# A change to a kernel

A Trainium2 kernel in Tile. Each change is traced through the code before it is run; then its result is given, and at the end why.

## The inputs

From the reference program:

~~~python
D_MODEL = 2048
BATCH = 1
SEQ = 512
DEPTH = 1
DEC_BATCH = 8
DEC_SEQ = 4
PAST_LEN = 4096
PAGE_SIZE = 128
D_MIX = D_MODEL
W_A = D_MIX // 2
W_B = D_MIX - W_A
HGRN_EXPAND = 128
H_A = W_A // HGRN_EXPAND
DK = HGRN_EXPAND
DV = W_A // H_A
CONV_W = 3
N_META = 16
CHUNK = 64
EPS = 1e-6
F_FLOOR = 1e-30
SPLITS = (W_A, W_A, W_A, W_A, W_B, W_B, W_B, W_B)
D_IN = sum(SPLITS)
kernel_name = "hymba_hgrn2_shortconv_decode_step"
_drawn_inputs = setup_inputs
def setup_inputs(seed: int = 0) -> dict:
    key = jax.random.key(seed)
    ks = jax.random.split(key, 12)
    f32 = jnp.float32
    return {
        "x_prompt": jax.random.normal(ks[0], (BATCH, SEQ, D_MODEL), f32),
        "x_sample": jax.random.normal(ks[1], (DEC_BATCH, DEC_SEQ, D_MODEL), f32),
        "state_hgrn": 0.5 * jax.random.normal(ks[2], (DEPTH, DEC_BATCH, H_A, DK, DV), f32),
        "state_conv": jax.random.normal(ks[3], (DEPTH, DEC_BATCH, CONV_W - 1, W_B), f32),
        "meta_tokens": jax.random.normal(ks[4], (N_META, D_MODEL), f32),
        "w_in": jax.random.normal(ks[5], (DEPTH, D_MODEL, D_IN), f32) * D_MODEL ** -0.5,
        "conv_w": jax.random.normal(ks[6], (DEPTH, CONV_W, W_B), f32) * CONV_W ** -0.5,
        "lb_param": 0.5 * jax.random.normal(ks[7], (DEPTH, H_A * DK), f32),
        "hgrn_norm_w": 1.0 + 0.02 * jax.random.normal(ks[8], (DEPTH, DV), f32),
        "w_out": jax.random.normal(ks[9], (DEPTH, D_MIX, D_MODEL), f32) * D_MIX ** -0.5,
        "pre_norm_w": 1.0 + 0.02 * jax.random.normal(ks[10], (DEPTH, D_MODEL), f32),
        "post_norm_w": 1.0 + 0.02 * jax.random.normal(ks[11], (DEPTH, D_MODEL), f32),
    }
def setup_inputs(seed=0):
    import zlib
    import numpy as np
    out = dict(_drawn_inputs(seed))
    spreads = {}
    factors = {}
    for name, (base, spread) in spreads.items():
        noise = np.random.default_rng([zlib.crc32(name.encode()), seed]).standard_normal(out[name].shape)
        drawn = base * np.exp(spread * noise) if base else spread * noise
        out[name] = __import__('jax').numpy.asarray(drawn.astype(out[name].dtype))
    for name, factor in factors.items():
        out[name] = (out[name] * factor).astype(out[name].dtype)
    return out
~~~

## The kernel

This version passes the check below.

~~~python
from contextlib import ExitStack
import concourse.bass as bass
import concourse.tile as tile
from concourse import mybir
from concourse.masks import make_identity
from concourse._compat import with_exitstack
F32 = mybir.dt.float32
F32R = mybir.dt.float32r
I32 = mybir.dt.int32
U8 = mybir.dt.uint8
AF = mybir.ActivationFunctionType
ALU = mybir.AluOpType
PSUM = bass.MemoryType.PSUM
P = 128
D = 2048
KT = D // P
SEQ = 512
NM = 16
NB = 8
TS = 4
NS = NB * TS
H = 8
LS = NM
L0 = NM + NS
TOK = NM + NS + SEQ
NOUT = NS + SEQ
HALF = L0 + SEQ // 2
W = SEQ // 2
MS = SEQ
EPS = 1e-6
FLOOR = 1e-30
KC = 8
LEVELS = (1, 2, 4, 8, 16, 32, 64)
KI = (0, 2, 1, 3)
QI = (2, 0, 3, 1)
EARLY = 7
class _InOrder:
    def __init__(self, tc, eng):
        self.tc, self.eng = tc, eng
    def __getattr__(self, name):
        op = getattr(self.eng, name)
        return lambda *a, **k: self.tc.keep_in_program_order(op(*a, **k))
@with_exitstack
def hymba_kernel(
    ctx: ExitStack,
    tc: tile.TileContext,
    x_prompt, x_sample, state_hgrn, state_conv, meta_tokens, w_in, conv_w, lb_param,
    hgrn_norm_w, w_out, pre_norm_w, post_norm_w, masks, bmask,
    y_prompt, y_sample, ns_hgrn_p, ns_conv_p, ns_hgrn_s, ns_conv_s,
):
    nc = tc.nc
    V, A, G, T = (_InOrder(tc, e) for e in (nc.vector, nc.scalar, nc.gpsimd, nc.tensor))
    const = ctx.enter_context(tc.tile_pool(name="const", bufs=1))
    wpool = ctx.enter_context(tc.tile_pool(name="wpool", bufs=1))
    mixp = ctx.enter_context(tc.tile_pool(name="mixp", bufs=1))
    ps_mm = ctx.enter_context(tc.tile_pool(name="ps_mm", bufs=3, space=PSUM))
    ps_lv = ctx.enter_context(tc.tile_pool(name="ps_lv", bufs=2, space=PSUM))
    ps_o = ctx.enter_context(tc.tile_pool(name="ps_o", bufs=1, space=PSUM))
    ps_tr = ctx.enter_context(tc.tile_pool(name="ps_tr", bufs=2, space=PSUM))
    xin = ExitStack()
    xpool = xin.enter_context(tc.tile_pool(name="xpool", bufs=1, side="right"))
    xh = xpool.tile([P, KT, TOK], F32R, name="xh")
    xl = xpool.tile([P, KT, TOK], F32R, name="xl")
    mixf = mixp.tile([P, KT, NOUT], F32, name="mixf")
    flat = mixf.rearrange("p e t -> p (e t)")
    pre = ExitStack()
    xr = pre.enter_context(tc.tile_pool(name="xr", bufs=1))
    XT = [(0, 96), (96, 200), (200, HALF), (HALF, HALF + P), (HALF + P, TOK)]
    xraw = [xr.tile([b - a, D], F32, name=f"xraw{i}") for i, (a, b) in enumerate(XT)]
    def load_x(i):
        a, b = XT[i]
        if i == 0:
            nc.sync.dma_start(xraw[0][L0:b], x_prompt[0, 0:b - L0])
            nc.sync.dma_start(wpr, pre_norm_w[0].rearrange("(r c) -> r c", c=P))
            nc.sync.dma_start(xraw[0][0:NM], meta_tokens)
            nc.sync.dma_start(xraw[0][LS:L0], x_sample.rearrange("b t d -> (b t) d"))
        else:
            nc.sync.dma_start(xraw[i], x_prompt[0, a - L0:b - L0])
    wts = {}
    raws = {}
    w2d = w_in[0]
    cols = [g * 1024 + i * P for i in range(H) for g in (1, 0, 2, 3, 5, 6, 4, 7)]
    nld = npr = 0
    def load_to(n):
        nonlocal nld
        while nld < min(n, len(cols) + KT):
            i = nld
            nld += 1
            src, c0 = (w2d, cols[i]) if i < len(cols) else (w_out[0], (i - len(cols)) * P)
            raws[i] = []
            for kc in range(KT // KC):
                raw = wpool.tile([P, KC, P], F32, name=f"raw_{i}_{kc}", tag="raw", bufs=4)
                nc.sync.dma_start(
                    raw,
                    src[kc * KC * P:(kc + 1) * KC * P, c0:c0 + P].rearrange("(k p) e -> p k e", p=P),
                )
                raws[i].append(raw)
    def prep_chunk(i, kc, sub):
        raw = raws[i][kc]
        wh = wpool.tile([P, KC, P], F32R, name=f"wh_{i}_{kc}", tag="wh", bufs=4)
        wl = wpool.tile([P, KC, P], F32R, name=f"wl_{i}_{kc}", tag="wl", bufs=4)
        A.copy(wh, raw)
        sub.tensor_tensor(wl, raw, wh.bitcast(F32), op=ALU.subtract)
        wts.setdefault(i, []).append((wh, wl))
    def prep_to(n):
        nonlocal npr
        load_to(n)
        while npr < min(n, len(cols) + KT):
            for kc in range(KT // KC):
                prep_chunk(npr, kc, V)
            raws.pop(npr)
            npr += 1
    ident = const.tile([P, P], F32, name="ident")
    make_identity(nc, ident)
    epst = const.tile([P, 1], F32, name="epst")
    V.memset(epst, EPS)
    mask = const.tile([P, 8, W], U8, name="mask")
    bm = const.tile([3 * NS, NB], F32, name="bm")
    cst = const.tile([P, 8, 18], F32, name="cst")
    lbp = xr.tile([8, P], F32, name="lbp")
    wpr = xr.tile([16, P], F32, name="wpr")
    rest = const.tile([32, P], F32, name="rest")
    V.memset(rest, 0.0)
    load_x(0)
    load_x(1)
    load_x(2)
    load_to(1)
    load_to(2)
    load_x(3)
    load_x(4)
    nc.sync.dma_start(lbp, lb_param[0].rearrange("(r c) -> r c", c=P))
    nc.sync.dma_start(rest[0:24], conv_w[0].rearrange("j (r c) -> (j r) c", c=P))
    nc.sync.dma_start(rest[24:25], hgrn_norm_w)
    scr = flat[0:NB * 2, 3 * D:3 * D + 1024]
    nc.sync.dma_start(scr, state_conv[0].rearrange("b j c -> (b j) c"))
    maskf = flat[:, 2 * D:2 * D + 1024].rearrange("p (l c) -> p l c", c=P)
    nc.sync.dma_start(maskf, masks)
    nc.sync.dma_start(bm, bmask)
    par = const.tile([P, P], F32, name="par")
    wpre = par[:, 0:16]
    lb = par[:, 32:40]
    oml = par[:, 40:48]
    hnw = par[:, 88:89]
    A.activation(par[:, 127:128], epst, AF.Sqrt)
    warm = ps_mm.tile([P, SEQ], F32, name="warm", tag="mm")
    for _ in range(8):
        T.matmul(warm[:, 0:P], ident, ident, start=True, stop=True)
    pt = ps_o.tile([P, SEQ], F32, name="pt_pre", tag="o")
    def cw(j, c):
        return par[:, 64 + j * 8 + c:64 + j * 8 + c + 1]
    def rsq(s, ss, n, p, scale):
        z = const.tile([P, 4], F32, name="rsq_z", tag="rsq_z", bufs=3)[:p, 0:n]
        u = const.tile([P, 4], F32, name="rsq_u", tag="rsq_u", bufs=3)[:p, 0:n]
        A.activation(s, ss, AF.Sqrt, bias=epst[0:p], scale=scale)
        V.tensor_scalar(z, ss, -0.5 * scale, -0.5 * EPS, op0=ALU.mult, op1=ALU.add)
        V.reciprocal(s, s)
        V.tensor_tensor(u, s, s, op=ALU.mult)
        V.tensor_tensor(u, u, z, op=ALU.mult)
        V.scalar_tensor_tensor(s, u, 1.5, s, op0=ALU.add, op1=ALU.mult)
    ssp = const.tile([P, 2, 5], F32, name="ssp")
    rst = const.tile([P, 5], F32, name="rst")
    ones = xpool.tile([P, P], F32, name="ones")
    rB = xpool.tile([P, TOK], F32, name="rB")
    r2B = xpool.tile([P, TOK], F32, name="r2B")
    V.memset(ones, 1.0)
    V.memset(ssp, 1.0)
    junk, junk2 = flat[:, 0:D // 2], flat[:, D:D + D // 2]
    def norm_x(i):
        n = XT[i][1] - XT[i][0]
        x = xraw[i]
        A.activation(junk[:n], x[:, 0:D // 2], AF.Square, accum_out=ssp[:n, 0, i:i + 1])
        V.scalar_tensor_tensor(junk2[:n], x[:, D // 2:D], 1.0, x[:, D // 2:D], op0=ALU.mult,
                               op1=ALU.mult, accum_out=ssp[:n, 1, i:i + 1])
    def scales(tiles):
        c0, c1 = XT[tiles[0]][0], XT[tiles[-1]][1]
        n = max(XT[i][1] - XT[i][0] for i in tiles)
        sl = slice(tiles[0], tiles[-1] + 1)
        ss, r = ssp[:n, 0, sl], rst[:n, sl]
        V.tensor_tensor(ss, ss, ssp[:n, 1, sl], op=ALU.add)
        rsq(r, ss, len(tiles), n, 1.0 / D)
        dgs = []
        for i in tiles:
            n = XT[i][1] - XT[i][0]
            dg = xr.tile([n, n], F32, name=f"dg{i}")
            V.tensor_scalar(dg, ident[0:n, 0:n], rst[:n, i:i + 1], None, op0=ALU.mult)
            dgs.append(dg)
        pr = ps_o.tile([P, SEQ], F32, name=f"pr{tiles[0]}", tag="o")
        def spread_():
            for i, dg in zip(tiles, dgs):
                a, b = XT[i]
                T.matmul(pr[:, a - c0:b - c0], ones[0:b - a], dg, start=True, stop=True)
            A.activation(rB[:, c0:c1], pr[:, 0:c1 - c0], AF.Copy)
            A.activation(r2B[:, c0:c1], pr[:, 0:c1 - c0], AF.Square)
        return spread_
    def turn_x(tiles, k):
        c0, c1 = XT[tiles[0]][0], XT[tiles[-1]][1]
        pool, tag = ((ps_tr, "tr"), (ps_lv, "lv"))[k % 2]
        pt = pool.tile([P, SEQ], F32, name=f"xt{tiles[0]}_{k}", tag=tag)[:, 0:c1 - c0]
        for i in tiles:
            a, b = XT[i]
            T.transpose(pt[:, a - c0:b - c0], xraw[i][:, k * P:(k + 1) * P], ident[0:b - a, 0:b - a])
        A.activation(xh[:, k, c0:c1], pt, AF.Identity, scale=wpre[:, k:k + 1])
        V.scalar_tensor_tensor(xl[:, k, c0:c1], pt, wpre[:, k:k + 1], xh[:, k, c0:c1].bitcast(F32),
                               op0=ALU.mult, op1=ALU.subtract)
    side = {"gen": None, "every": 0, "n": 0}
    def start(gen, every):
        side.update(gen=gen, every=every, n=0)
    def tick():
        side["n"] += 1
        if side["gen"] is not None and side["n"] % side["every"] == 0:
            if next(side["gen"], 0) == 0:
                side["gen"] = None
    def mmtile(n, lo, hf):
        c0, c1 = ((lo, HALF), (HALF, TOK))[hf]
        return ps_mm.tile([P, SEQ], F32, name=f"mm{n}_{hf}", tag="mm")[:, 0:c1 - c0], c0, c1
    def mmk(n, out, k):
        o, c0, c1 = out
        wh, wl = (t[:, k % KC, :] for t in wts[n][k // KC])
        T.matmul(o, wh, xh[:, k, c0:c1], start=(k == 0), stop=False)
        T.matmul(o, wh, xl[:, k, c0:c1], start=False, stop=False)
        T.matmul(o, wl, xh[:, k, c0:c1], start=False, stop=(k == KT - 1))
    def projh(n, lo, hf):
        out = mmtile(n, lo, hf)
        for k in range(KT):
            mmk(n, out, k)
            tick()
        if hf:
            wts.pop(n)
        return out[0]
    def pieces(hf, o, lo, q_order=False):
        e, od = (W, 0) if q_order else (0, W)
        base = HALF if hf else lo
        def part(c, n, off, rev):
            return o[:, c - base:c - base + n], rB[:, c:c + n], off, rev
        if hf == 0:
            return part(lo, L0 - lo, MS, 0), part(L0, P, e, 0), part(L0 + P, P, od, 1)
        return part(HALF, P, e + P, 0), part(HALF + P, P, od + P, 1)
    def dst(t, off, n, rev):
        r = t[:, off:off + n]
        return r[:, ::-1] if rev else r
    T.transpose(pt[:, 0:16], wpr, ident[0:16, 0:16])
    V.tensor_copy(wpre, pt[:, 0:16])
    norm_x(0)
    for k in range(KT):
        turn_x((0, 1), k)
        if k == 10:
            prep_chunk(0, 0, G)
        if k == 14:
            prep_chunk(0, 1, G)
    f0 = mmtile(0, 0, 0)
    for k in range(4):
        turn_x((2,), k)
    for k in range(KT):
        mmk(0, f0, k)
        if k + 4 < KT:
            turn_x((2,), k + 4)
    prep_chunk(1, 0, V)
    norm_x(1)
    prep_chunk(1, 1, G)
    norm_x(2)
    npr = 2
    q0 = mmtile(1, LS, 0)
    for k in range(8):
        mmk(1, q0, k)
    spread_ = scales((0, 1, 2))
    for k in range(8, KT):
        if k == 9:
            spread_()
        if k >= 10:
            turn_x((3, 4), k - 10)
        mmk(1, q0, k)
    f1 = mmtile(0, 0, 1)
    for k in range(KT):
        mmk(0, f1, k)
        if k + 6 < KT:
            turn_x((3, 4), k + 6)
    norm_x(3)
    norm_x(4)
    scales((3, 4))()
    V, A, G, T = nc.vector, nc.scalar, nc.gpsimd, nc.tensor
    T.transpose(pt[:, 32:40], lbp, ident[0:8, 0:8])
    V.tensor_copy(lb, pt[:, 32:40])
    lbm = const.tile([P, 8], F32, name="lbm")
    lbe = const.tile([P, 8], F32, name="lbe")
    V.tensor_tensor(lbm, lb, lb, op=ALU.max)
    V.tensor_tensor(lbm, lb, lbm, op=ALU.subtract)
    A.activation(lbe, lbm, AF.Sigmoid)
    A.activation(lbm, lbm, AF.Sigmoid, scale=-1.0)
    V.reciprocal(lbm, lbm)
    V.tensor_tensor(lbe, lbe, lbm, op=ALU.mult)
    V.reciprocal(lbm, lbe)
    V.tensor_tensor(lbe, lbe, lbm, op=ALU.mult)
    V.tensor_tensor(lb, lbe, lbe, op=ALU.subtract)
    V.tensor_scalar(oml, lb, -1.0, 1.0, op0=ALU.mult, op1=ALU.add)
    V.tensor_copy(mask[:, :, 0:P], maskf)
    V.tensor_copy(mask[:, :, P:W], maskf)
    cbuf = const.tile([P, 8, 16], F32, name="cbuf")
    def small_rest():
        pt = ps_o.tile([P, SEQ], F32, name="pt_rest", tag="o")
        T.transpose(pt[:, 0:32], rest, ident[0:32, 0:32])
        V.tensor_copy(par[:, 64:96], pt[:, 0:32])
        for c in range(8):
            T.transpose(pt[:, 128 + c * 16:144 + c * 16], scr[:, c * P:(c + 1) * P], ident[0:16, 0:16])
        V.tensor_copy(cbuf.rearrange("p c r -> p (c r)"), pt[:, 128:256])
    first = {(0, 0): f0[0], (1, 0): q0[0], (0, 1): f1[0]}
    pre.close()
    convp = xin.enter_context(tc.tile_pool(name="convp", bufs=1, side="right"))
    att = ExitStack()
    work = att.enter_context(tc.tile_pool(name="work", bufs=1))
    a_t = work.tile([P, 2 * W + P], F32, name="a_t")
    as_t = work.tile([NS, NS], F32, name="as_t")
    q_m = work.tile([P, NB * 36], F32, name="q_m")
    ssq = work.tile([P, 5], F32, name="ssq")
    for t in (a_t, as_t, q_m):
        G.memset(t, 0.0)
    G.memset(ssq, 1.0)
    def tl(name, n, bufs=1, p=P, dt=F32, pool=None):
        return (pool or work).tile([p, n], dt, name=name, tag=name, bufs=bufs)
    def pairs(t, m):
        return (t[:, 0:2 * (m + W)].rearrange("p (two s) -> p two s", two=2)[:, :, 0:W]
                .rearrange("p two (n q) -> p n two q", q=2 * m)[:, :, :, 0:m])
    def halves(t, m):
        return t.rearrange("p (n two m) -> p n two m", two=2, m=m)
    def spread(t, n, m):
        return t.rearrange("p two (n o) -> p n two o", o=1).to_broadcast([P, n, 2, m])
    def head(h, n0):
        f = tl("f", 640)
        kb = tl("kb", 640)
        prep_to(n0 + 2)
        for hf in range(2):
            o = first[n0, hf] if (n0, hf) in first else projh(n0, 0, hf)
            for src, r, off, rev in pieces(hf, o, 0):
                V.tensor_tensor(dst(f, off, src.shape[-1], rev), src, r, op=ALU.mult)
        fu, ku = f[:, 0:TOK], kb[:, 0:TOK]
        A.activation(ku, fu, AF.Sigmoid, scale=-1.0)
        A.activation(fu, fu, AF.Sigmoid)
        V.tensor_scalar(fu, fu, oml[:, h:h + 1], lb[:, h:h + 1], op0=ALU.mult, op1=ALU.add)
        V.tensor_scalar(fu, fu, FLOOR, None, op0=ALU.max)
        V.tensor_scalar(ku, ku, oml[:, h:h + 1], None, op0=ALU.mult)
        prep_to(n0 + 3)
        q = tl("q", 640)
        for hf in range(2):
            o = first[n0 + 1, hf] if (n0 + 1, hf) in first else projh(n0 + 1, LS, hf)
            for src, r, off, rev in pieces(hf, o, LS, True):
                V.tensor_tensor(dst(q, off, src.shape[-1], rev), src, r, op=ALU.mult)
        prep_to(n0 + 4)
        if h == 0:
            small_rest()
        vt = tl("vt", 624)
        for hf in range(2):
            o = projh(n0 + 2, 0, hf)
            for src, r, off, rev in pieces(hf, o, 0):
                V.tensor_tensor(dst(vt, off, src.shape[-1], rev), src, r, op=ALU.mult)
        A.copy(
            vt[:, MS + L0:624].rearrange("p (r t) -> p r t", r=2),
            vt[:, MS + NM:MS + L0].rearrange("p (o t) -> p o t", o=1).to_broadcast([P, 2, NS]),
        )
        g = tl("g", NOUT)
        start(attend(h, f, kb, q, vt, g), 6 if h == H - 1 else 8)
        prep_to(n0 + 5)
        for hf in range(2):
            o = projh(n0 + 3, LS, hf)
            c = slice(0, HALF - LS) if hf == 0 else slice(HALF - LS, NOUT)
            zs = tl("zs", HALF - LS, bufs=2, pool=convp)[:, 0:o.shape[-1]]
            V.tensor_tensor(g[:, c], o, rB[:, c.start + LS:c.stop + LS], op=ALU.mult)
            A.activation(zs, g[:, c], AF.Sigmoid)
            V.tensor_tensor(g[:, c], g[:, c], zs, op=ALU.mult)
    def attend(h, f, kb, q, vt, g):
        s0 = work.tile([P, NB, P], F32, name="s0", tag="s0", bufs=1)
        nc.gpsimd.dma_start(s0, state_hgrn[0, :, h].rearrange("b k v -> k b v"))
        vps = ps_tr.tile([P, SEQ], F32, name="vps", tag="tr")
        for j in range(4):
            T.transpose(vps[:, j * P:(j + 1) * P], vt[:, j * P:(j + 1) * P], ident)
        v = tl("v", SEQ)
        A.copy(v, vps)
        yield
        vps2 = ps_tr.tile([P, SEQ], F32, name="vps2", tag="tr")
        T.transpose(vps2[0:NM, 0:P], vt[:, MS:MS + NM], ident)
        T.transpose(vps2[0:3 * NS, P:2 * P], vt[:, MS + NM:624], ident)
        vm = tl("vm", P, p=NM)
        vs = tl("vs", P, p=NS)
        vh = tl("vh", P, p=3 * NS, dt=F32R)
        A.copy(vm, vps2[0:NM, 0:P])
        A.copy(vs, vps2[0:NS, P:2 * P])
        A.copy(vh, vps2[0:3 * NS, P:2 * P])
        V.tensor_tensor(vh[NS:2 * NS], vps2[NS:2 * NS, P:2 * P], vh[NS:2 * NS].bitcast(F32),
                        op=ALU.subtract)
        vbd = tl("vbd", NB * P, p=3 * NS, dt=F32R)
        V.tensor_tensor(
            vbd.rearrange("p (b v) -> p b v", b=NB),
            vh.bitcast(F32).rearrange("p (o v) -> p o v", o=1).to_broadcast([3 * NS, NB, P]),
            bm.rearrange("p (b o) -> p b o", o=1).to_broadcast([3 * NS, NB, P]), op=ALU.mult,
        )
        def level_s(li, m):
            pss = ps_tr.tile([P, SEQ], F32, name="lvs", tag="tr")[0:NS, 0:NS]
            T.matmul(pss, kb[:, MS + NM:MS + L0], q[:, MS:MS + NS], start=True, stop=True)
            mk = mask[0:NS, li, 0:NS]
            if m:
                V.copy_predicated(halves(as_t, m)[:, :, 1, :], halves(mk, m)[:, :, 1, :],
                                  halves(pss, m)[:, :, 1, :])
            else:
                V.copy_predicated(as_t, mk, pss)
        yield
        ps = ps_lv.tile([P, SEQ], F32, name="lv0", tag="lv")
        for r in range(4):
            kr = (r + 2) % 4
            T.matmul(ps[:, r * P:(r + 1) * P], kb[:, kr * P:(kr + 1) * P], q[:, r * P:(r + 1) * P],
                     start=True, stop=True)
        V.copy_predicated(
            a_t[:, 0:SEQ].rearrange("p (r c) -> p r c", c=P),
            mask[:, 0, 0:P].rearrange("p (o c) -> p o c", o=1).to_broadcast([P, 4, P]),
            ps.rearrange("p (r c) -> p r c", c=P),
        )
        level_s(0, 0)
        V.tensor_tensor(
            q[:, 0:SEQ].rearrange("p (h c) -> p h c", h=2), q[:, 0:SEQ].rearrange("p (h c) -> p h c", h=2),
            f[:, 0:SEQ].rearrange("p (h c) -> p h c", h=2)[:, ::-1, :], op=ALU.mult,
        )
        V.tensor_tensor(q[:, MS:MS + NS], q[:, MS:MS + NS], f[:, MS + NM:MS + L0], op=ALU.mult)
        kbs = tl("kbs", 3 * NS)
        p4 = None
        pm = f
        for li, m in enumerate(LEVELS):
            n = W // (2 * m)
            kc = tl("kc", W, bufs=2)
            A.copy(halves(kc, m), pairs(kb, m))
            yield
            ps = ps_lv.tile([P, SEQ], F32, name="lv", tag="lv")
            for j in range(2):
                T.matmul(ps[:, j * P:(j + 1) * P], kc[:, j * P:(j + 1) * P],
                         pairs(q, m)[:, j * n // 2:(j + 1) * n // 2], start=True, stop=True)
            V.copy_predicated(pairs(a_t, m), halves(mask[:, li + 1, :], m), halves(ps[:, 0:W], m))
            if m <= 2:
                level_s(li + 1, m)
            w = W // m
            pk = pm[:, 1:1 + 2 * (w - 1)].rearrange("p (two s) -> p two s", two=2)[:, :, ::2]
            pq = pm[:, 0:2 * (w + 1)].rearrange("p (two s) -> p two s", two=2)[:, ::-1, 0:w:2]
            V.tensor_tensor(pairs(kb, m), pairs(kb, m), spread(pk, n, m), op=ALU.mult)
            V.tensor_tensor(pairs(q, m), pairs(q, m), spread(pq, n, m), op=ALU.mult)
            if m <= 8:
                e = MS + (L0 if m <= 2 else NM)
                kv = halves(kb[:, MS:e], m)[:, :, 0, :]
                pv = pm[:, MS // m:e // m].rearrange("p (n two) -> p n two", two=2)
                V.tensor_tensor(kv, kv, pv[:, :, 1:2].to_broadcast([P, (e - MS) // (2 * m), m]), op=ALU.mult)
            if m <= 2:
                qv = halves(q[:, MS:MS + NS], m)[:, :, 1, :]
                pv = pm[:, (MS + NM) // m:(MS + L0) // m].rearrange("p (n two) -> p n two", two=2)
                V.tensor_tensor(qv, qv, pv[:, :, 0:1].to_broadcast([P, NS // (2 * m), m]), op=ALU.mult)
            end = {1: TOK, 2: TOK, 4: MS + NM}.get(m, MS)
            pn = tl(f"p{2 * m}", end // (2 * m) + 2)
            V.tensor_tensor(pn[:, 0:end // (2 * m)], pm[:, 0:end // m:2], pm[:, 1:end // m:2], op=ALU.mult)
            if 2 * m == TS:
                V.tensor_copy(
                    kbs.rearrange("p (r t) -> p r t", r=3),
                    kb[:, MS + NM:MS + L0].rearrange("p (o t) -> p o t", o=1).to_broadcast([P, 3, NS]),
                )
                V.tensor_copy(
                    q_m.rearrange("p (b s) -> p b s", s=36)[:, :, 0:TS],
                    q[:, MS:MS + NS].rearrange("p (b t) -> p b t", t=TS),
                )
                p4 = pn[:, (MS + NM) // TS:(MS + L0) // TS]
            pm = pn
        p128 = pm
        yield
        kps = ps_tr.tile([P, SEQ], F32, name="kps", tag="tr")
        for j in range(4):
            T.transpose(kps[:, j * P:(j + 1) * P], kb[:, j * P:(j + 1) * P], ident)
        kt = work.tile([P, 624], F32, name="kt", tag="vt")[:, 0:SEQ]
        A.copy(kt, kps)
        kps2 = ps_tr.tile([P, SEQ], F32, name="kps2", tag="tr")
        T.transpose(kps2[0:NM, 0:P], kb[:, MS:MS + NM], ident)
        T.transpose(kps2[0:3 * NS, P:2 * P], kbs, ident)
        ktm = tl("ktm", P, p=NM)
        kh = tl("kh", P, p=3 * NS, dt=F32R)
        A.copy(ktm, kps2[0:NM, 0:P])
        A.copy(kh, kps2[0:3 * NS, P:2 * P])
        V.tensor_tensor(kh[2 * NS:3 * NS], kps2[2 * NS:3 * NS, P:2 * P],
                        kh[2 * NS:3 * NS].bitcast(F32), op=ALU.subtract)
        st = work.tile([P, 5, P], F32, name="st", tag="st", bufs=1)
        yield
        dm = ps_tr.tile([P, SEQ], F32, name="dm", tag="tr")
        T.matmul(dm[:, 0:P], ktm, vm, start=True, stop=True)
        V.tensor_copy(st[:, 0, :], dm[:, 0:P])
        ds = ps_tr.tile([P, SEQ], F32, name="ds", tag="tr")
        for j in range(4):
            c = slice(j * P, (j + 1) * P)
            T.matmul(ds[:, c], kt[:, c], v[:, c], start=True, stop=True)
        for j in range(4):
            i = KI[j]
            V.scalar_tensor_tensor(st[:, j + 1, :], st[:, j, :], p128[:, i:i + 1],
                                   ds[:, i * P:(i + 1) * P], op0=ALU.mult, op1=ALU.add)
        nc.gpsimd.dma_start(ns_hgrn_p[0, 0, h], st[:, 4, :])
        yield
        po = ps_o.tile([P, SEQ], F32, name="po", tag="o")
        for j in range(4):
            c = slice(j * P, (j + 1) * P)
            cq = slice(QI[j] * P, (QI[j] + 1) * P)
            T.matmul(po[:, c], a_t[:, cq], v[:, KI[j] * P:(KI[j] + 1) * P], start=True, stop=False)
            T.matmul(po[:, c], q[:, cq], st[:, j, :], start=False, stop=True)
        sq = tl("f", 640)
        A.activation(sq[:, 0:SEQ], po, AF.Square)
        yield
        pso = ps_tr.tile([P, SEQ], F32, name="pso", tag="tr")
        po_s = pso[0:NS, 0:P]
        T.matmul(po_s, as_t, vs, start=True, stop=False)
        for b in range(NB):
            T.matmul(po_s, q_m[:, b * NS:(b + 1) * NS], s0[:, b, :], start=False, stop=(b == NB - 1))
        A.activation(sq[0:NS, SEQ:640], po_s, AF.Square)
        V.tensor_reduce(ssq[:, 0:4], sq[:, 0:SEQ].rearrange("p (j v) -> p j v", v=P),
                        axis=mybir.AxisListType.X, op=ALU.add)
        V.tensor_reduce(ssq[0:NS, 4:5], sq[0:NS, SEQ:640], axis=mybir.AxisListType.X, op=ALU.add)
        z, u, r = tl("rz", 5), tl("ru", 5), tl("rr", 5)
        V.tensor_scalar(z, ssq, 1.0 / P, EPS, op0=ALU.mult, op1=ALU.add)
        V.tensor_scalar(u.bitcast(I32), z.bitcast(I32), 1, None, op0=ALU.logical_shift_right)
        V.tensor_scalar(r.bitcast(I32), u.bitcast(I32), -1.0, float(0x5F3759DF), op0=ALU.mult, op1=ALU.add)
        for _ in range(3):
            V.tensor_tensor(u, r, r, op=ALU.mult)
            V.scalar_tensor_tensor(u, u, -0.5, z, op0=ALU.mult, op1=ALU.mult)
            V.scalar_tensor_tensor(r, u, 1.5, r, op0=ALU.add, op1=ALU.mult)
        V.tensor_tensor(
            sq[:, 0:SEQ].rearrange("p (j v) -> p j v", v=P), po.rearrange("p (j v) -> p j v", v=P),
            r[:, 0:4].rearrange("p (j o) -> p j o", o=1).to_broadcast([P, 4, P]), op=ALU.mult,
        )
        V.tensor_scalar(sq[0:NS, SEQ:640], po_s, r[0:NS, 4:5], None, op0=ALU.mult)
        V.tensor_tensor(s0, s0, p4.rearrange("p (b o) -> p b o", o=1).to_broadcast([P, NB, P]),
                        op=ALU.mult)
        for i in range(2):
            yield
            dss = ps_tr.tile([P, SEQ], F32, name="dss", tag="tr")
            T.matmul(dss, kh, vbd[:, i * SEQ:(i + 1) * SEQ], start=True, stop=True)
            V.tensor_tensor(s0[:, 4 * i:4 * i + 4, :], s0[:, 4 * i:4 * i + 4, :],
                            dss.rearrange("p (b v) -> p b v", v=P), op=ALU.add)
        nc.gpsimd.dma_start(ns_hgrn_s[0, :, h].rearrange("b k v -> k b v"), s0)
        yield
        yield
        mps = ps_tr.tile([P, SEQ], F32, name="mps", tag="tr")
        for j in range(4):
            T.transpose(mps[:, j * P:(j + 1) * P], sq[:, j * P:(j + 1) * P], ident)
        def quad(t):
            return t.rearrange("p (j two c) -> p j two c", two=2, c=P)
        for two in range(2):
            src = quad(mps)[:, :, two, ::-1] if two else quad(mps)[:, :, two, :]
            V.scalar_tensor_tensor(quad(mixf[:, h, NS:NOUT])[:, :, two, :], src, hnw,
                                   quad(g[:, NS:NOUT])[:, :, two, :], op0=ALU.mult, op1=ALU.mult)
        yield
        mps2 = ps_tr.tile([P, SEQ], F32, name="mps2", tag="tr")
        T.transpose(mps2[:, 0:NS], sq[0:NS, SEQ:640], ident[0:NS, 0:NS])
        V.scalar_tensor_tensor(mixf[:, h, 0:NS], mps2[:, 0:NS], hnw, g[:, 0:NS],
                               op0=ALU.mult, op1=ALU.mult)
    def conv(c, n0):
        lo = NM - 2
        prep_to(n0 + 2)
        cs = tl("cs", TOK - lo, pool=convp)
        for hf in range(2):
            o = projh(n0, lo, hf)
            c0 = hf * (HALF - lo)
            c1 = c0 + o.shape[-1]
            V.tensor_tensor(cs[:, c0:c1], o, r2B[:, c0 + lo:c1 + lo], op=ALU.mult)
        prep_to(n0 + 3)
        u = tl("u", SEQ + 2, pool=convp)
        us = convp.tile([P, NB, 6], F32, name="us", tag="us", bufs=1)
        V.tensor_copy(us[:, :, 0:2], cbuf[:, c, :].rearrange("p (b j) -> p b j", j=2))
        for hf in range(2):
            o = projh(n0 + 1, lo, hf)
            if hf == 0:
                V.tensor_tensor(u[:, 0:2], o[:, 0:2], cs[:, 0:2], op=ALU.mult)
                V.tensor_tensor(
                    us[:, :, 2:6], o[:, 2:2 + NS].rearrange("p (b t) -> p b t", t=TS),
                    cs[:, 2:2 + NS].rearrange("p (b t) -> p b t", t=TS), op=ALU.mult,
                )
                V.tensor_tensor(u[:, 2:2 + W], o[:, 2 + NS:], cs[:, 2 + NS:HALF - lo], op=ALU.mult)
            else:
                V.tensor_tensor(u[:, 2 + W:], o, cs[:, HALF - lo:], op=ALU.mult)
        y = tl("y", NOUT, pool=convp)
        yp = y[:, NS:NOUT]
        ysm = y[:, 0:NS].rearrange("p (b t) -> p b t", t=TS)
        for j in range(3):
            src = u[:, j:j + SEQ]
            ssrc = us[:, :, j:j + TS]
            if j == 0:
                V.tensor_scalar(yp, src, cw(j, c), None, op0=ALU.mult)
                V.tensor_scalar(ysm, ssrc, cw(j, c), None, op0=ALU.mult)
            else:
                V.scalar_tensor_tensor(yp, src, cw(j, c), yp, op0=ALU.mult, op1=ALU.add)
                V.scalar_tensor_tensor(ysm, ssrc, cw(j, c), ysm, op0=ALU.mult, op1=ALU.add)
        V.tensor_copy(cst[:, c, 0:2], u[:, SEQ:SEQ + 2])
        V.tensor_copy(cst[:, c, 2:18].rearrange("p (b j) -> p b j", j=2), us[:, :, 4:6])
        sls = (slice(0, HALF - LS), slice(HALF - LS, NOUT))
        V.tensor_tensor(y, y, rB[:, LS:TOK], op=ALU.mult)
        prep_to(n0 + 4)
        for hf in range(2):
            o = projh(n0 + 2, LS, hf)
            V.tensor_tensor(y[:, sls[hf]], o, y[:, sls[hf]], op=ALU.mult)
        prep_to(n0 + 5)
        gz = convp.tile([P, TOK - lo], F32, name="gz", tag="cs")
        for hf in range(2):
            o = projh(n0 + 3, LS, hf)
            zs = tl("zs", HALF - LS, bufs=2, pool=convp)[:, 0:o.shape[-1]]
            V.tensor_tensor(gz[:, sls[hf]], o, rB[:, sls[hf].start + LS:sls[hf].stop + LS], op=ALU.mult)
            A.activation(zs, gz[:, sls[hf]], AF.Sigmoid)
            V.tensor_tensor(gz[:, sls[hf]], gz[:, sls[hf]], zs, op=ALU.mult)
            V.tensor_tensor(mixf[:, 8 + c, sls[hf]], y[:, sls[hf]], gz[:, sls[hf]], op=ALU.mult)
    for i in range(H):
        head(i, 8 * i)
        conv(i, 8 * i + 4)
        assert side["gen"] is None
    att.close()
    opa = ctx.enter_context(tc.tile_pool(name="opa", bufs=1))
    mh = [opa.tile([P, NOUT], F32R, name=f"mh{e}") for e in range(EARLY)]
    ml = [opa.tile([P, NOUT], F32R, name=f"ml{e}") for e in range(EARLY)]
    SA = NS + W
    osplit = ((0, SA), (SA, NOUT))
    def split(e, c0, c1):
        A.copy(mh[e][:, c0:c1], mixf[:, e, c0:c1])
        V.tensor_tensor(ml[e][:, c0:c1], mixf[:, e, c0:c1], mh[e][:, c0:c1].bitcast(F32), op=ALU.subtract)
    for e in range(EARLY):
        split(e, 0, NOUT)
    xin.close()
    op = ctx.enter_context(tc.tile_pool(name="op", bufs=1, side="right"))
    mh += [op.tile([P, NOUT], F32R, name=f"mh{e}") for e in range(EARLY, KT)]
    ml += [op.tile([P, NOUT], F32R, name=f"ml{e}") for e in range(EARLY, KT)]
    for c0, c1 in osplit:
        for e in range(EARLY, KT):
            split(e, c0, c1)
    cso = op.tile([18, SEQ], F32, name="cso", tag="wpo", bufs=2)
    cso2 = op.tile([18, SEQ], F32, name="cso2", tag="wpo", bufs=2)
    for i, t in enumerate((cso, cso2)):
        pc = ps_tr.tile([P, SEQ], F32, name="pc", tag="tr")
        for c in range(4):
            T.transpose(pc[0:18, c * P:(c + 1) * P], cst[:, 4 * i + c, :], ident)
        A.copy(t, pc[0:18, :])
        cc = slice(i * SEQ, (i + 1) * SEQ)
        nc.gpsimd.dma_start(ns_conv_p[0, 0, :, cc], t[0:2])
        nc.gpsimd.dma_start(ns_conv_s[0, :, :, cc].rearrange("b j c -> (b j) c"), t[2:18])
    yts = op.tile([NS, D], F32, name="yts")
    RT = [(0, NS, yts)] + [(NS + i * P, NS + (i + 1) * P, flat[:, i * D:(i + 1) * D]) for i in range(4)]
    HR = ((1, 2, 0), (3, 4))
    acc = op.tile([P, 5, 5], F32, name="acc")
    V.memset(acc, 0.0)
    xs_ = {}
    def load_res(i):
        a, b, _ = RT[i]
        t = op.tile([P, D], F32, name="xres", tag="xres", bufs=4)[0:b - a]
        src = x_sample.rearrange("b t d -> (b t) d") if i == 0 else x_prompt[0, a - NS:b - NS]
        nc.gpsimd.dma_start(t, src)
        xs_[i] = t
    n0 = len(cols)
    yTs = ([], [])
    wpos = {}
    later = []
    def outp(d, hf):
        c0, c1 = osplit[hf]
        ps = ps_mm.tile([P, SEQ], F32, name="omm", tag="mm")
        o = ps[:, 0:c1 - c0]
        for e in range(KT):
            wh, wl = (t[:, e % KC, :] for t in wts[n0 + d][e // KC])
            T.matmul(o, wh, mh[e][:, c0:c1], start=(e == 0), stop=False)
            T.matmul(o, wh, ml[e][:, c0:c1], start=False, stop=False)
            T.matmul(o, wl, mh[e][:, c0:c1], start=False, stop=(e == KT - 1))
            if later and e >= 2:
                fn, *args = later.pop(0)
                fn(*args)
        if hf:
            wts.pop(n0 + d)
        yT = op.tile([P, c1 - c0], F32, name=f"yT{hf}", tag=f"yT{hf}", bufs=4)
        A.copy(yT, o)
        yTs[hf].append((d, yT))
    def turn_y(hf, slot):
        c0 = osplit[hf][0]
        ds_ = [d for d, _ in yTs[hf]]
        nd = len(ds_) * P
        off = ds_[0] * P
        wp = wpos[off // SEQ][:, off % SEQ:off % SEQ + nd]
        for i in HR[hf]:
            a, b, yt = RT[i]
            n = b - a
            pool, tag = ((ps_tr, "tr"), (ps_lv, "lv"))[i % 2]
            pt = pool.tile([P, SEQ], F32, name="yps", tag=tag)[0:n, 0:nd]
            for k, (_, yT) in enumerate(yTs[hf]):
                T.transpose(pt[:, k * P:(k + 1) * P], yT[:, a - c0:b - c0], ident)
            ys = yt[:, off:off + nd]
            A.activation(ys, pt, AF.Square, accum_out=acc[0:n, i, slot:slot + 1])
            V.tensor_tensor(ys, pt, wp[0:n], op=ALU.mult)
        yTs[hf].clear()
    def finish(hf):
        rows = HR[hf]
        if hf == 0:
            load_res(0)
        nr = len(rows)
        ss = op.tile([P, 3], F32, name="oss", tag="oss", bufs=2)[:, 0:nr]
        rs = op.tile([P, 3], F32, name="ors", tag="ors", bufs=2)[:, 0:nr]
        lo = min(rows)
        V.tensor_reduce(ss, acc[:, lo:lo + nr, :], axis=mybir.AxisListType.X, op=ALU.add)
        rsq(rs, ss, nr, P, 1.0 / D)
        for i in rows:
            a, b, yt = RT[i]
            n = b - a
            out = y_sample.rearrange("b t d -> (b t) d") if i == 0 else y_prompt[0, a - NS:b - NS]
            r = rs[0:n, i - lo:i - lo + 1]
            if hf == 0:
                V.scalar_tensor_tensor(yt, yt, r, xs_[i], op0=ALU.mult, op1=ALU.add)
                nc.sync.dma_start(out, yt)
                continue
            for c0, c1, e in ((0, 704, V), (1408, D, G), (704, 1408, V)):
                c = slice(c0, c1)
                if e is V:
                    V.scalar_tensor_tensor(yt[:, c], yt[:, c], r, xs_[i][:, c], op0=ALU.mult, op1=ALU.add)
                else:
                    A.activation(yt[:, c], yt[:, c], AF.Copy, scale=r)
                    G.tensor_tensor(yt[:, c], yt[:, c], xs_[i][:, c], op=ALU.add)
                (nc.sync if e is V else nc.scalar).dma_start(out[:, c], yt[:, c])
    def load_wpo(g):
        wpo = op.tile([P, SEQ], F32, name="wpo", tag="wpo", bufs=2)
        nc.gpsimd.dma_start(wpo, post_norm_w[:, g * SEQ:(g + 1) * SEQ].to_broadcast([P, SEQ]))
        wpos[g] = wpo
    for d in range(KT - 2):
        prep_to(n0 + d + 2)
        if d % 4 == 0:
            load_wpo(d // 4)
        for hf in range(2):
            outp(d, hf)
            if d % 4 == 3:
                later.append((turn_y, hf, d // 4))
    prep_to(n0 + KT)
    outp(KT - 2, 0)
    for i in (3, 4, 1, 2):
        load_res(i)
    outp(KT - 1, 0)
    later.append((turn_y, 0, 3))
    later.append((finish, 0))
    outp(KT - 2, 1)
    later.append((turn_y, 1, 3))
    outp(KT - 1, 1)
    turn_y(1, 4)
    finish(1)
_INS = ['x_prompt', 'x_sample', 'state_hgrn', 'state_conv', 'meta_tokens', 'w_in', 'conv_w',
        'lb_param', 'hgrn_norm_w', 'w_out', 'pre_norm_w', 'post_norm_w']
_OUTS = [((1, 512, 2048), 'float32'), ((8, 4, 2048), 'float32'), ((1, 1, 8, 128, 128), 'float32'),
         ((1, 1, 2, 1024), 'float32'), ((1, 8, 8, 128, 128), 'float32'), ((1, 8, 2, 1024), 'float32')]
def _constants():
    import numpy as np
    t = np.arange(P)
    m = np.zeros((P, 8, P), np.float32)
    m[:, 0] = np.eye(P, dtype=np.float32)
    for i, w in enumerate(LEVELS):
        ok = (t[:, None] // (2 * w) == t[None, :] // (2 * w)) & (t[:, None] // w != t[None, :] // w)
        m[:, i + 1] = ok
    b = (np.arange(3 * NS)[:, None] % NS // TS == np.arange(NB)[None, :]).astype(np.float32)
    return m, b
def kernel(**inputs):
    import numpy as _np
    import concourse.bacc as _bacc
    import concourse.tile as _tile
    from concourse import mybir as _mybir
    from concourse.bass_utils import run_bass_kernel_spmd as _run
    nc = _bacc.Bacc("TRN2", target_bir_lowering=False, num_devices=1)
    arrays, args = {}, []
    given = [(n, _np.ascontiguousarray(inputs[n])) for n in _INS]
    given += list(zip(("masks", "bmask"), _constants()))
    for name, a in given:
        arrays[f"in_{name}_dram"] = a
        args.append(nc.dram_tensor(f"in_{name}_dram", a.shape, _mybir.dt.from_np(a.dtype), kind="ExternalInput").ap())
    for i, (shape, dtype) in enumerate(_OUTS):
        dt = _mybir.dt.from_np(_np.dtype(dtype))
        args.append(nc.dram_tensor(f"out_{i}_dram", shape, dt, kind="ExternalOutput").ap())
    with _tile.TileContext(nc) as tc:
        hymba_kernel(tc, *args)
    r = _run(nc, [arrays], core_ids=[0])
    return tuple(r.results[0][f"out_{i}_dram"] for i in range(len(_OUTS)))
~~~

## The check

Each version is built for the chip and then run in the instruction-level simulator with its race detector on. The run must end, and the outputs must be finite and agree with the reference within bounds. A version can fail by a data race, a semaphore race, a deadlock, NaN or inf, wrong values, a read of memory that it has not written, or a refusal by the build. The simulator fills memory that was never written with NaN and refuses most reads of bytes that still belong to an earlier tile. Tile gives a tile its slot at its first write; tiles of one tag take their slots in the order in which the code first writes them, while other ready work may be reordered; a deadlock over slots is found when the kernel is built.

## Change 1, to the kernel above

~~~diff
--- before.py
+++ after.py
@@ -143,8 +143,10 @@
     hnw = par[:, 88:89]
     A.activation(par[:, 127:128], epst, AF.Sqrt)
     warm = ps_mm.tile([P, SEQ], F32, name="warm", tag="mm")
-    for _ in range(8):
-        T.matmul(warm[:, 0:P], ident, ident, start=True, stop=True)
+    def keep_busy(n):
+        for _ in range(n):
+            T.matmul(warm[:, 0:P], ident, ident, start=True, stop=True)
+    keep_busy(8)
     pt = ps_o.tile([P, SEQ], F32, name="pt_pre", tag="o")
     def cw(j, c):
         return par[:, 64 + j * 8 + c:64 + j * 8 + c + 1]
@@ -241,43 +243,46 @@
     T.transpose(pt[:, 0:16], wpr, ident[0:16, 0:16])
     V.tensor_copy(wpre, pt[:, 0:16])
     norm_x(0)
-    for k in range(KT):
+    KA = 7
+    for k in range(KA):
         turn_x((0, 1), k)
-        if k == 10:
-            prep_chunk(0, 0, G)
-        if k == 14:
+        keep_busy(0)
+    for k in range(KA):
+        turn_x((2,), k)
+    prep_chunk(0, 0, V)
+    f0 = mmtile(0, 0, 0)
+    mm_done = 0
+    for k in range(KA, KT):
+        turn_x((0, 1, 2), k)
+        if k == 9:
             prep_chunk(0, 1, G)
-    f0 = mmtile(0, 0, 0)
-    for k in range(4):
-        turn_x((2,), k)
-    for k in range(KT):
-        mmk(0, f0, k)
-        if k + 4 < KT:
-            turn_x((2,), k + 4)
-    prep_chunk(1, 0, V)
+        if k == 13:
+            prep_chunk(1, 0, G)
+        if k >= KA + 3:
+            mmk(0, f0, mm_done)
+            mm_done += 1
+    prep_chunk(1, 1, V)
     norm_x(1)
-    prep_chunk(1, 1, G)
     norm_x(2)
     npr = 2
+    for k in range(mm_done, KT):
+        mmk(0, f0, k)
     q0 = mmtile(1, LS, 0)
-    for k in range(8):
-        mmk(1, q0, k)
     spread_ = scales((0, 1, 2))
-    for k in range(8, KT):
-        if k == 9:
+    for k in range(KT):
+        if k == 11:
             spread_()
-        if k >= 10:
-            turn_x((3, 4), k - 10)
+        if k >= 9:
+            turn_x((3, 4), k - 9)
         mmk(1, q0, k)
     f1 = mmtile(0, 0, 1)
     for k in range(KT):
         mmk(0, f1, k)
-        if k + 6 < KT:
-            turn_x((3, 4), k + 6)
+        if k + 7 < KT:
+            turn_x((3, 4), k + 7)
     norm_x(3)
     norm_x(4)
     scales((3, 4))()
-    V, A, G, T = nc.vector, nc.scalar, nc.gpsimd, nc.tensor
     T.transpose(pt[:, 32:40], lbp, ident[0:8, 0:8])
     V.tensor_copy(lb, pt[:, 32:40])
     lbm = const.tile([P, 8], F32, name="lbm")
@@ -292,6 +297,7 @@
     V.tensor_tensor(lbe, lbe, lbm, op=ALU.mult)
     V.tensor_tensor(lb, lbe, lbe, op=ALU.subtract)
     V.tensor_scalar(oml, lb, -1.0, 1.0, op0=ALU.mult, op1=ALU.add)
+    V, A, G, T = nc.vector, nc.scalar, nc.gpsimd, nc.tensor
     V.tensor_copy(mask[:, :, 0:P], maskf)
     V.tensor_copy(mask[:, :, P:W], maskf)
     cbuf = const.tile([P, 8, 16], F32, name="cbuf")
~~~

### Trace

1. The diff, hunk by hunk.
 - Hunk 1: the eight warm-up matmuls move into `keep_busy(n)`, which writes `warm[:, 0:P]` (tag `mm`, 3 slots) and is called with 8.
 - Hunk 2a: `turn_x` is re-cut as `(0, 1)` for k 0..6, `(2,)` for k 0..6 and `(0, 1, 2)` for k 7..15. It touches tags `tr` and `lv`, `xh` and `xl`. `keep_busy(0)` is called inside.
 - Hunk 2b: `prep_chunk` for (0,0), (0,1), (1,0) and (1,1) changes place, and all but (0,1) change engine (now V, G, G, V), touching tags `raw`, `wh` and `wl`.
 - Hunk 2c: the `f0` matmuls start at k = 10 with counter `mm_done`, and the rest run after `norm_x(2)`.
 - Hunk 2d: `q0` runs k 0..15 in one loop, with `spread_()` at 11. `turn_x((3, 4), ...)` moves to offsets 9 and 7.
 - Hunk 3: `V, A, G, T = nc.vector, nc.scalar, nc.gpsimd, nc.tensor` moves from just after `scales((3, 4))()` to after the `oml` line. The lines between touch `pt` (tag `o`, 1 slot), `lb`, `lbm`, `lbe` and `oml`.

2. `keep_busy`. `keep_busy(8)` emits the same eight matmuls on the same operands. `keep_busy(0)` has an empty range and emits nothing, so `warm` gains no later writer. Its slot is free after the eight matmuls. Tag `mm` first writes run `warm`, `f0`, `q0`, `f1`, then `projh` tiles. With three slots, `f1` takes `warm`'s slot, whose accessors all lie earlier on T. This closes.

3. Does `turn_x((0, 1, 2), k)` fit and cover its columns? HALF = 16 + 32 + 256 = 304, so `pt` is `[:, 0:304]`, 1216 bytes of a 2048-byte bank. The three transposes write columns 0..95, 96..199 and 200..303. They are disjoint and nothing accumulates. `wpre` is written by `V.tensor_copy(wpre, pt[:, 0:16])` earlier. For k 0..6, columns 0..199 come from the first loop and 200..303 from the second. For k 7..15 all 304 come from the third. Every `xh[:, k, 0:304]` and `xl[:, k, 0:304]` is therefore written.

4. Are the `f0` operands written first? At loop k = 10, `mmk(0, f0, 0)` runs, needing `wts[0][0]` (from `prep_chunk(0, 0, V)` before the loop) and `xh[:, 0]`. At k = 13, `mmk(0, f0, 3)` runs. At k = 15, `mmk(0, f0, 5)` runs, still below KC = 8, so still chunk 0. `mm_done` ends at 6, and the later loop runs 6..15, using `wts[0][1]` from k = 8, prepared at loop k = 9. `start` is true only at 0 and `stop` only at 15. The other writes between them go to `tr` and `lv` banks, so the accumulation in `f0`'s bank is undisturbed, as the Trainium skill's page on PSUM confines the clearing to the bank being written.

5. Weight slots. Tags `wh` and `wl` have four slots each, taken in the order (0,0), (0,1), (1,0), (1,1), which is exactly four. `raw` also has four, filled by `load_to(2)`. The lists in `wts[0]` and `wts[1]` are appended in kc order. The G subtraction reads SBUF `raw` and `wh` and writes SBUF `wl`, so there is no PSUM operand on that engine. `npr = 2` follows. No fault here.

6. `q0` and the `(3, 4)` turns. The `q0` loop turns k - 9 = 0..6. The `f1` loop turns k + 7 = 7..15 for k = 0..8. All 16 are covered, and at `mmk(0, f1, k)` index k was turned before it: `f1` k = 0 needs turn 0 from the `q0` loop, k = 7 needs turn 7 issued at k = 0, k = 15 needs turn 15 issued at k = 8. `scales((0, 1, 2))` follows `norm_x(2)`, so its `ssp` inputs are written. Closed.

7. Now tag `o`. `pt = ps_o.tile([P, SEQ], F32, name="pt_pre", tag="o")` comes from `ps_o`, which has `bufs=1`. It is first written by `T.transpose(pt[:, 0:16], wpr, ...)`. The next tiles of the tag are `pr = ps_o.tile(..., name=f"pr{tiles[0]}", tag="o")`, as `pr0` and `pr3`. After both of them the code writes and reads `pt` again: `T.transpose(pt[:, 32:40], lbp, ident[0:8, 0:8])` and `V.tensor_copy(lb, pt[:, 32:40])`. A tile is released only when all its accessors are done, so `pr0` cannot have the single slot until these two have run.

8. How could the version before the change get through? There, `V, A, G, T` are rebound to the bare engines before `T.transpose(pt[:, 32:40], ...)`. That transpose has no program-order tie to the earlier T instructions. Its inputs are `lbp` (a DMA that needs nothing from the norm work) and `ident`, so it is ready work that can be placed ahead of `pr0`'s matmuls. The copy to `lb` can move ahead likewise. Then `pt_pre` is released and `pr0` gets the bank.

9. After the change, T is still `_InOrder` at that line, so the transpose goes through `self.tc.keep_in_program_order(op(...))`. The earlier `spread_` matmuls `T.matmul(pr[:, a - c0:b - c0], ones[0:b - a], dg, ...)` also go through it. The chain is as follows:
 - `pr0`'s first matmul needs the only `o` slot, hence the release of `pt_pre`.
 - The release needs `T.transpose(pt[:, 32:40], ...)` and the V copy that reads it.
 - That transpose must follow, on T, the kept-in-order matmuls into `pr0` and `pr3`.
 The chain returns to its start.

10. Can any line open the cycle? A second slot would, but `ps_o` has one. `pr0` going first would need its first write before that of `pt[:, 0:16]`, yet the code writes `pt` first, and `wpre` from it feeds every `turn_x`. A release of `pt` between its two uses would need a separate tile, and both uses go through the one `pt` object. The body of `keep_in_program_order` is not printed, but its name and the wrapper say that it fixes the order of the instructions passed to it, and both instructions in question are on the same engine. The cycle stands and does not depend on timing.

11. The remaining moved lines (`lbm`, `lbe`, `oml`) only gain ordering on V and A. Their tiles are in `const` under their own names, so they add no slot wait. The mask copies and `small_rest` keep the bare engines. `small_rest`'s `pt_rest` also uses tag `o`, later in code order, and is not reached first.

12. Weighing. The re-cut loops, slots and operands hold up. The moved rebinding pins the second use of `pt_pre` behind `pr0` in a one-slot PSUM tag, while `pr0` waits for that use. This is certain on every schedule and shows when slots are assigned in the build, before any value is computed. The forecast is a deadlock over the `o` slot.

Verdict before the run: it deadlocks (chance of passing: 4 in 100).

### Result

The version deadlocked.

~~~text
DeadlockException: Deadlock detected!
Tile pr0_351 (needed by I-395, InstMatmult from kernel.py::42) is waiting for a slot of tag 'o' of pool 'ps_o' (bufs=1); all of that tag's slots are held by pt_pre_137.
Tile wh_2_0_604 (needed by I-606, InstTensorCopy from kernel.py::102) is waiting for a slot of tag 'wh' of pool 'wpool' (bufs=4); all of that tag's slots are held by wh_0_0_212, wh_0_1_235, wh_1_0_272, wh_1_1_297.
Tile raw_4_0_797 (needed by I-798, InstDMACopy from kernel.py::93) is waiting for a slot of tag 'raw' of pool 'wpool' (bufs=4); all of that tag's slots are held by raw_2_0_600, raw_2_1_602, raw_3_0_667, raw_3_1_669.
If the tiles on a line above must be live at the same time, raise bufs= for their tag or give some of them another tag.
  line 772, in kernel: with _tile.TileContext(nc) as tc:
~~~

## Trying a fix

Step 9 found the cycle: `pr0_351`, needed by I-395, waits for tag `o` (`bufs=1`), held by `pt_pre_137`. The `wh` and `raw` lines are likely its backlog. The `lb` transpose needs a tile first written after `pr3`, which keeps the moved rebinding.

~~~diff
--- before.py
+++ after.py
@@ -284,6 +284,7 @@
     norm_x(4)
     scales((3, 4))()
-    T.transpose(pt[:, 32:40], lbp, ident[0:8, 0:8])
-    V.tensor_copy(lb, pt[:, 32:40])
+    ptl = ps_o.tile([P, SEQ], F32, name="pt_lb", tag="o")
+    T.transpose(ptl[:, 0:8], lbp, ident[0:8, 0:8])
+    V.tensor_copy(lb, ptl[:, 0:8])
     lbm = const.tile([P, 8], F32, name="lbm")
     lbe = const.tile([P, 8], F32, name="lbe")
~~~

`pt_pre` now ends at the copy to `wpre`, so tag `o` passes through `pr0`, `pr3`, `pt_lb` and `pt_rest` in code order, and every slot wait points backwards. The eight columns copied are exactly those transposed. PSUM keeps its eight banks, since the new tile shares the slot. The `wh` and `raw` waits should clear once the `f1` matmuls run. A second fault in the re-cut prologue remains a small risk. Chance of passing: 93 in 100.

The patched version passed the check.

The run confirms that a separate `pt_lb` lets the build finish and the outputs pass; the patched version was not run on a chip. The patch cures the fault and keeps the moved rebinding. It gives up one freedom: the `lb` transpose now also waits until `pr3` is released. `prep_to` and `small_rest` needed no mending. That the `wh` and `raw` waits were backlog fits the pass.

## Why change 1 failed

The deciding rule has two halves: a slot is released after all accessors of its tile, which comes from how Tile handles slots, and the kept order on `T` comes from the code. Before the change, the rebinding stood above the second use of `pt`, so that transpose and the copy to `lb` that reads it could be placed ahead of the matmuls into `pr0`. That freedom protected the one-slot tag.

On a chip. The build stops while the instructions are being ordered, so no program exists and nothing reaches a chip.

The trace in hindsight. The forecast was right, and steps 7 to 9 decided it. Step 10 took the meaning of `keep_in_program_order` from its name, as its body is not printed; the result bears that reading out. Step 8's account of how the earlier version placed the transpose fits its pass, though its schedule is not shown. The pass of the patched version, which splits the tile and leaves the re-cut loops alone, agrees with the counts in steps 3 to 6. Step 11 is wrong on one name: `oml` is not a tile of its own but a slice of the `const` tile `par`, as `lb` is; it still adds no slot wait.

To carry over. When a change widens the stretch of code issued in enforced program order, check every tile that is used again in that stretch after later tiles of its tag have been first written there. With one slot, one such later tile is enough to close a cycle if the reuse must follow its first write; with N slots, the Nth later tile can then close it, if none of the earlier tiles can be released before it.
